# A change to a kernel

A Trainium2 kernel in Tile. Each change is traced through the code before it is run; then its result is given, and at the end why.

## The inputs

From the reference program:

~~~python
D_MODEL = 1024
BATCH = 1
SEQ = 512
DEPTH = 2
N_MEM = 256
N_A_LAYERS = DEPTH // 2
N_B_LAYERS = DEPTH - N_A_LAYERS
QBLOCK = 128
TOK_HEADS = 12
HEAD_DIM = 64
MEM_HEADS = 4
MEM_HEAD_DIM = 64
TOK_WIDTH = TOK_HEADS * HEAD_DIM
MEM_WIDTH = MEM_HEADS * MEM_HEAD_DIM
MIX_WIDTH = TOK_WIDTH + MEM_WIDTH
MLA_Q_RANK = 256
MLA_KV_RANK = 128
MLA_NOPE = 64
MLA_ROPE = 32
MLA_V = HEAD_DIM
ROPE_THETA = 10000.0
MLA_IN = MLA_Q_RANK + MLA_KV_RANK + MLA_ROPE + MEM_WIDTH
NSA_GROUPS = 2
NSA_HPG = TOK_HEADS // NSA_GROUPS
NSA_BRANCHES = 3
CMP_LEN = 32
CMP_STRIDE = 16
CMP_HIDDEN = 256
SEL_LEN = 64
SEL_TOPK = 16
WINDOW = 512
NSA_IN = TOK_WIDTH + TOK_HEADS * NSA_BRANCHES + MEM_WIDTH
NSA_KV = NSA_BRANCHES * 2 * NSA_GROUPS * HEAD_DIM
D_FF = 2816
DN_ALPHA = (2 * DEPTH) ** 0.25
DN_BETA = (8 * DEPTH) ** -0.25
LN_EPS = 1e-5
RMS_EPS = 1e-6
NEG = -1e30
FORCE_BONUS = 1e4
kernel_name = "yoco_mla_nsa_macaron_deepnorm_mem"
_drawn_inputs = setup_inputs
def setup_inputs(seed: int = 0) -> dict:
    key = jax.random.key(seed)
    ks = jax.random.split(key, 20)
    def nrm(k, shape, fan_in, gain=1.0):
        return jax.random.normal(k, shape, jnp.float32) * (gain * fan_in ** -0.5)
    def gain(k, shape):
        return 1.0 + 0.02 * jax.random.normal(k, shape, jnp.float32)
    return {
        "x": jax.random.normal(ks[0], (BATCH, SEQ, D_MODEL), jnp.float32),
        "mem": jax.random.normal(ks[1], (BATCH, N_MEM, D_MODEL), jnp.float32),
        "ln_g": gain(ks[2], (DEPTH, 3, D_MODEL)),
        "ln_b": 0.02 * jax.random.normal(ks[3], (DEPTH, 3, D_MODEL), jnp.float32),
        "ffn_w_gu": nrm(ks[4], (DEPTH, 2, D_MODEL, 2 * D_FF), D_MODEL),
        "ffn_w_down": nrm(ks[5], (DEPTH, 2, D_FF, D_MODEL), D_FF, DN_BETA),
        "w_mem_kv": nrm(ks[6], (DEPTH, D_MODEL, 2 * MEM_WIDTH), D_MODEL),
        "w_out": nrm(ks[7], (DEPTH, MIX_WIDTH, D_MODEL), MIX_WIDTH, DN_BETA),
        "mla_w_in": nrm(ks[8], (N_A_LAYERS, D_MODEL, MLA_IN), D_MODEL),
        "mla_q_norm_g": gain(ks[9], (N_A_LAYERS, MLA_Q_RANK)),
        "mla_kv_norm_g": gain(ks[10], (N_A_LAYERS, MLA_KV_RANK)),
        "mla_w_uq": nrm(ks[11], (N_A_LAYERS, MLA_Q_RANK, TOK_HEADS * (MLA_NOPE + MLA_ROPE)), MLA_Q_RANK),
        "mla_w_ukv": nrm(ks[12], (N_A_LAYERS, MLA_KV_RANK, TOK_HEADS * (MLA_NOPE + MLA_V)), MLA_KV_RANK),
        "nsa_w_in": nrm(ks[13], (N_B_LAYERS, D_MODEL, NSA_IN), D_MODEL),
        "nsa_w_kv": nrm(ks[14], (D_MODEL, NSA_KV), D_MODEL),
        "cmp_pos": 0.1 * jax.random.normal(ks[15], (2, CMP_LEN, HEAD_DIM), jnp.float32),
        "cmp_w1": nrm(ks[16], (2, CMP_LEN * HEAD_DIM, CMP_HIDDEN), CMP_LEN * HEAD_DIM),
        "cmp_b1": 0.02 * jax.random.normal(ks[17], (2, CMP_HIDDEN), jnp.float32),
        "cmp_w2": nrm(ks[18], (2, CMP_HIDDEN, HEAD_DIM), CMP_HIDDEN),
    }
def setup_inputs(seed=0):
    import zlib
    import numpy as np
    out = dict(_drawn_inputs(seed))
    spreads = {}
    factors = {'mla_q_norm_g': 8.0,
     'mla_kv_norm_g': 8.0,
     'cmp_pos': 5.886,
     'cmp_b1': 28.247,
     'mem': 3.036,
     'w_mem_kv': 2.87}
    for name, (base, spread) in spreads.items():
        noise = np.random.default_rng([zlib.crc32(name.encode()), seed]).standard_normal(out[name].shape)
        drawn = base * np.exp(spread * noise) if base else spread * noise
        out[name] = __import__('jax').numpy.asarray(drawn.astype(out[name].dtype))
    for name, factor in factors.items():
        out[name] = (out[name] * factor).astype(out[name].dtype)
    return out
~~~

## The kernel

This version passes the check below. Parts that the changes do not touch are left out, as marked.

~~~python
import math
from contextlib import ExitStack
import numpy as np
import concourse.bass as bass
import concourse.tile as tile
from concourse import mybir
from concourse._compat import with_exitstack
F32 = mybir.dt.float32
F32R = mybir.dt.float32r
BF16 = mybir.dt.bfloat16
AF = mybir.ActivationFunctionType
ALU = mybir.AluOpType
AX = mybir.AxisListType
PSUM = bass.MemoryType.PSUM
P = 128
T = 512
D = 1024
NT = 4
NKT = 8
NFF = 22
HEADS = 12
NPAIR = 6
ALPHA = 4.0 ** 0.25
LN_EPS = 1e-5
# ... lines 25 to 31 stand in the diff
def _unit_order():
    order = []
    def ffn(l, f, s):
        for m0, n in GROUPS:
            for m in range(m0, m0 + n):
                for g in range(2):
                    order.append(("gu", (l, f, m, g), 1024, s))
# ... lines 39 to 73 left out
def tile_trunk(ctx: ExitStack, tc, a: dict, out):
    nc = tc.nc
    order = _unit_order()
    const = ctx.enter_context(tc.tile_pool(name="const", bufs=1))
# ... lines 78 to 81 left out
    class W:
        pos = 0
# ... lines 84 to 89 left out
    def prep():
# ... lines 91 to 104 left out
        eng = nc.gpsimd if W.scope is None else nc.vector
# ... lines 106 to 115 left out
    def ahead(look):
        while W.done < len(order) and W.done <= W.pos + look:
            s = order[W.done][3]
            if s is not None and s != W.scope and not (W.scope is None and W.early < 3):
                break
            if s is not None and W.scope is None:
                W.early += 1
            prep()
    def split(hi, lo, src, scale=None, eng=None):
        eng = eng or nc.vector
        if scale is None:
            nc.scalar.copy(hi, src)
            eng.tensor_tensor(lo, src, hi.bitcast(F32), op=ALU.subtract)
        else:
            nc.scalar.mul(hi, src, scale)
            nc.vector.scalar_tensor_tensor(lo, src, scale, hi.bitcast(F32),
                                           op0=ALU.mult, op1=ALU.subtract)
    def zero(t):
        nc.vector.memset(t.bitcast(F32), 0.0)
    cst = const.tile([P, 400], F32, name="cst")
# ... lines 136 to 149 stand in the diff
    class PS:
        pass
    def psum_pool(side, name):
        old = getattr(PS, side + "_st", None)
        if old is not None:
            old.close()
        st = ExitStack()
        pool = st.enter_context(tc.tile_pool(name=f"{name}_{side}", bufs=1, space=PSUM, side=side,
                                             reuse_waits="tile"))
        setattr(PS, side, pool)
        setattr(PS, side + "_st", st)
    def bank(i):
        i %= 8
        return (PS.left if i < 5 else PS.right).tile([P, 512], F32, tag=f"b{i}", name="bank")
    def stile():
# ... lines 165 to 174 stand in the diff
        return PS.right.tile([P, 512], F32, tag="o", name="o")
    def open_f(scope):
        F.st = ExitStack()
        F.xp = F.st.enter_context(tc.tile_pool(name=f"xp{scope}", bufs=1, reuse_waits="tile"))
        W.extra = F.st.enter_context(tc.tile_pool(name=f"wx{scope}", bufs=3, reuse_waits="tile"))
        F.sm = F.st.enter_context(tc.tile_pool(name=f"sm{scope}", bufs=2, reuse_waits="tile"))
        F.x = [F.xp.tile([P, D], F32, name=f"x{t}") for t in range(NT)]
# ... lines 182 to 188 left out
    def right_pool(name, bufs=1):
        st = ExitStack()
        pool = st.enter_context(tc.tile_pool(name=name, bufs=bufs, side="right", reuse_waits="tile"))
        return st, pool
    def load_gb(l, i):
        F.g = F.xp.tile([P, D], F32, tag="g", name="g")
        F.b = F.xp.tile([P, D], F32, tag="b", name="b")
# ... lines 196 to 198 left out
        F.xhi = F.xp.tile([P, NKT, T], F32R, tag="xhi", name="xhi")
        F.xlo = F.xp.tile([P, NKT, T], F32R, tag="xlo", name="xlo")
    def residual(t, ps, first, last):
        st = F.sm.tile([P, 4], F32, name="st") if last else None
# ... lines 203 to 208 left out
    def norm_tile(t, st, spill=None, final=False):
# ... lines 210 to 213 left out
        nc.scalar.activation(junk, x, AF.Square, bias=nmu, accum_out=ss)
        nc.vector.scalar_tensor_tensor(x, x, nmu, F.g, op0=ALU.add, op1=ALU.mult)
        nc.vector.tensor_scalar(ss, ss, 1.0 / D, LN_EPS, op0=ALU.mult, op1=ALU.add)
        nc.gpsimd.tensor_tensor(rstd, ss, mhalf[:, 0:1], op=ALU.pow)
        nc.vector.scalar_tensor_tensor(x, x, rstd, F.b, op0=ALU.mult, op1=ALU.add)
# ... lines 219 to 231 left out
    def mm3(ps, ahi, alo, bhi, blo, first, last):
        nc.tensor.matmul(ps, lhsT=ahi, rhs=bhi, start=first, stop=False)
        nc.tensor.matmul(ps, lhsT=ahi, rhs=blo, start=False, stop=False)
        nc.tensor.matmul(ps, lhsT=alo, rhs=bhi, start=False, stop=last)
# ... lines 236 to 263 left out
    def ffn(l, f, i, halves, spill=None, final=False, mid=None, hook=None):
        hst, hp = right_pool(f"h{l}{f}")
        load_gb(l, i)
        for gi, (m0, n) in enumerate(GROUPS):
# ... lines 268 to 289 left out
            for j in range(j0, n):
                pp = []
# ... lines 292 to 297 left out
            last = gi == len(GROUPS) - 1
            if gi == 2 and mid is not None:
                mid()
            def on_tile(t, ps):
                st = residual(t, ps, gi == 0, last)
# ... lines 303 to 313 left out
        M.st, M.mp = right_pool("memp")
# ... lines 315 to 320 left out
    def memory_kv():
        mhi, mlo, mp = M.hi, M.lo, M.mp
        for l in range(2):
            kv = mp.tile([P, 1024], F32, name="kv", bufs=1)
# ... lines 325 to 332 left out
            for j in range(2):
                ps = bank(2 + j)
                js = slice(j * P, (j + 1) * P)
# ... lines 336 to 341 left out
        M.st.close()
    def flipped(pget, js, par, eng):
        tb = ttile()
        for c, (j, i) in enumerate(js):
            nc.tensor.transpose(tb[:, c * P:(c + 1) * P], pget(i, j), ident)
        n = len(js) * P
# ... lines 348 to 368 stand in the diff
        F.kv = kv = F.mp.tile([P, 1024], F32, tag="mx1", name="mkv")
        nc.sync.dma_start(kv, m_dram[l])
        F.qm = [mix_tile(5), mix_tile(4)]
        F.km = [mix_tile(3), mix_tile(2)]
        for pr in range(2):
            km = F.km[pr]
            nc.gpsimd.memset(km[0:64, :, 256:512].bitcast(F32), 0.0)
            nc.gpsimd.memset(km[64:128, :, 0:256].bitcast(F32), 0.0)
# ... lines 377 to 425 stand in the diff
            for g in list(live):
                try:
                    next(g)
                except StopIteration:
                    live.remove(g)
    def mla_in(cT):
        tst, tp = right_pool("mtmp", 2)
# ... lines 433 to 476 left out
    def mla_heads(cT):
        st = ExitStack()
        hp = st.enter_context(tc.tile_pool(name="mh", bufs=1, reuse_waits="tile"))
        F.pt = hp
# ... lines 481 to 487 left out
        uv, uk, uq, qts, pbuf = [], [], {}, {}, {}
        def vproj(t):
            if not uv:
                uv.append(unit("wuv", (), 2))
            whi, wlo = uv[0]
            q = slice(t * P, (t + 1) * P)
            for g in range(2):
                p = jtile()
                c = slice(g * 384, g * 384 + 384)
# ... lines 497 to 513 stand in the diff
                if not uk:
                    uk.append(unit("wuk", (), 1))
                p = jtile()
                c = slice(pr * P, (pr + 1) * P)
                mm3(p, uk[0][0][:, c], uk[0][1][:, c], cT[:, 0, 2, :], cT[:, 1, 2, :], True, True)
                for e in range(2):
                    r = slice(64 * e, 64 * e + 64)
                    k = kx[e][pr % 2]
                    split(k[r, 0, :], k[r, 1, :], p[r, :])
                if pr % 2 == 0:
                    uq[0] = unit("wuq", (pr // 2,), 1)
                yield
            p = jtile()
            for k in range(2):
                o = ((pr % 2) * 2 + par) * 256 + k * P
                mm3(p, uq[0][0][:, o:o + P], uq[0][1][:, o:o + P], cT[:, 0, k, :], cT[:, 1, k, :],
                    k == 0, k == 1)
# ... lines 531 to 552 stand in the diff
                q = slice(i * P, (i + 1) * P)
                n = (i + 1) * P
                nk = max(n, 256)
                po = pp[:, P_OFF[i]:P_OFF[i] + n]
                mm3(s[:, :nk], qt[:, 0, q], qt[:, 1, q], k[:, 0, :nk], k[:, 1, :nk], True, False)
# ... lines 558 to 585 stand in the diff
    def shared_pool():
        S.st = ExitStack()
        sp = S.st.enter_context(tc.tile_pool(name="shared", bufs=1, reuse_waits="tile"))
# ... lines 589 to 597 stand in the diff
        nc.scalar.copy(S.ko[0:64, 1, :], alk[0:64, :])
        pos = zp.tile([P, 2, 16], F32, name="pos")
        nc.gpsimd.dma_start(pos, a["cpos"])
        b1 = zp.tile([64, 2, 256], F32, name="b1")
        nc.gpsimd.dma_start(b1, a["cmp_b1"].to_broadcast([64, 2, 256]))
        ws = [unit("wkf", (i,), 4) for i in range(4)]
        ps = [bank(i) for i in range(4)]
# ... lines 605 to 608 left out
        for j in range(2):
# ... lines 610 to 615 left out
            for e in range(2):
# ... lines 617 to 620 left out
                nc.vector.tensor_tensor(zf[:, :, :, 0:31], win,
                                        pos[:, j, 8 * e:8 * e + 8, None, None].to_broadcast([P, 8, 2, 31]),
                                        op=ALU.add)
                zv = zh[:, :, 8 * e:8 * e + 8, :].rearrange("p s a (g n) -> p s a g n", g=2)
                split(zv[:, 0], zv[:, 1], zf)
# ... lines 626 to 636 stand in the diff
            q = slice(t * P, (t + 1) * P)
            for k in range(NKT):
                hi, lo = wv[k // 4]
                c = slice(k % 4 * 256, k % 4 * 256 + 256)
                mm3(p[:, 0:256], F.xhi[:, k, q], F.xlo[:, k, q], hi[:, c], lo[:, c], k == 0, k == NKT - 1)
            nc.scalar.copy(S.v[:, t], p[:, 0:256].rearrange("p (r d) -> p r d", r=2))
        for j in range(2):
# ... lines 644 to 666 left out
            p = bank(4 + j)
            for k in range(2):
                w = slice(k * P, (k + 1) * P)
                if j == 0:
                    mm3(p[:, 0:64], hi[:, w], lo[:, w], hT[:, 0, k, :], hT[:, 1, k, :], k == 0, k == 1)
# ... lines 672 to 685 stand in the diff
        def gates_qmem(t):
            ps = bank(t)
            q = slice(t * P, (t + 1) * P)
            for k in range(NKT):
                hi, lo = ws[k // 3]
# ... lines 691 to 697 stand in the diff
                nc.tensor.transpose(pt[:, b * P:(b + 1) * P], c[:, b * P:(b + 1) * P], ident)
# ... lines 699 to 705 stand in the diff
        for i in range(3):
# ... lines 707 to 848 stand in the diff
        m = F.mix[MIXORDER[k]]
        return m[:, 0, t * P:(t + 1) * P], m[:, 1, t * P:(t + 1) * P]
    def out_early(l):
        F.wo, F.acc = [], {t: pair(t) for t in range(2)}
        for k in range(NOUT):
            F.wo.append(unit("wo", (l, MIXORDER[k]), NOUT - 1 - k))
            for t in range(2):
                prod(F.acc[t], F.wo[k], out_lhs(k, t), k == 0, False)
                yield
    def out_proj(l):
# ... lines 859 to 865 left out
        def on_tile(t, ps):
            st = residual(t, ps, True, True)
# ... lines 868 to 875 left out
    sst, sp = right_pool("x0")
# ... lines 877 to 891 left out
    F.mix = {}
    mst, F.mp = right_pool("mix0")
# ... lines 894 to 911 left out
    zst.close()
    F.mix = {}
    mst, F.mp = right_pool("mix1")
# ... lines 915 to 926 stand in the diff
    out_proj(1)
    mst.close()
    ffn(1, 1, 2, True, final=True)
    close_f()
    S.st.close()
    PS.left_st.close()
    PS.right_st.close()
    assert W.pos == len(order)
def _slopes(n):
    def pow2(k):
        s = 2.0 ** (-8.0 / k)
        return [s ** (i + 1) for i in range(k)]
    c = 2 ** math.floor(math.log2(n))
    return np.asarray(pow2(c) + pow2(2 * c)[0::2][:n - c], np.float32)
def _round12(v):
    m, e = np.frexp(np.asarray(v, np.float64))
    return np.ldexp(np.round(m * 4096.0) / 4096.0, e)
def _constants():
    f = np.float32
    c = {}
    cst = np.zeros((P, 400), f)
# ... lines 948 to 957 stand in the diff
    freq = (f(10000.0) ** (-np.arange(16, dtype=f) / f(16))).astype(f)
    ang = (np.arange(T, dtype=f)[:, None] * freq[None, :]).astype(f)
    co, si = np.cos(ang.astype(np.float64)), np.sin(ang.astype(np.float64))
    rope = np.zeros((P, 2, NT, 32), f)
    ct = np.concatenate([co, co], 1).reshape(NT, P, 32).transpose(1, 0, 2)
    sn = np.concatenate([-si, si], 1).reshape(NT, P, 32).transpose(1, 0, 2)
    rope[:, 0], rope[:, 1] = ct, sn
    c["rope"] = rope
    sc = 96.0 ** -0.5
    cs = np.zeros((P, 2, T), f)
    cosr = np.concatenate([co, co], 1).T * sc
    sinr = np.concatenate([-si, si], 1).T * sc
    cs[0:64, 0] = sc
    cs[64:96, 0], cs[96:128, 0] = cosr, sinr
    cs[0:32, 1], cs[32:64, 1] = cosr, sinr
# ... lines 973 to 982 stand in the diff
        for r in range(4):
            alk[base + r] = pos - (128 * r + 64)
        alk[base + 4:base + 6] = 1.0
        alk[base + 6:base + 12] = alk[base:base + 6]
# ... lines 987 to 1004 stand in the diff
    o = {}
    x = g["x"][0]
    o["x"] = x.reshape(NT, P, D)
    o["xT"] = x.T.reshape(2, 4, P, 2, 256).transpose(3, 0, 2, 1, 4)
    o["memT"] = g["mem"][0].T.reshape(NKT, P, 256).transpose(1, 0, 2)
# ... lines 1010 to 1030 left out
    nope, x1, x2 = wq[..., 0:64], wq[..., 64:80], wq[..., 80:96]
# ... lines 1032 to 1041 left out
    kv = g["nsa_w_kv"].reshape(8, P, 3, 2, P)
# ... lines 1043 to 1066 left out
~~~

## The check

Each version is built for the chip and then run in the instruction-level simulator with its race detector on. The run must end, and the outputs must be finite and agree with the reference within bounds. A version can fail by a data race, a semaphore race, a deadlock, NaN or inf, wrong values, a read of memory that it has not written, or a refusal by the build. The simulator fills memory that was never written with NaN and refuses most reads of bytes that still belong to an earlier tile. Tile gives a tile its slot at its first write; tiles of one tag take their slots in the order in which the code first writes them, while other ready work may be reordered; a deadlock over slots is found when the kernel is built.

## Change 1, to the kernel above

~~~diff
--- before.py
+++ after.py
@@ -25,7 +25,7 @@
 RMS_EPS = 1e-6
 NEG = -1e30
 GROUPS = ((0, 6), (6, 6), (12, 4), (16, 6))
-NKEY = 32 + 1024
+NKEY = 1024
 MIXORDER = (6, 7, 0, 1, 2, 3, 4, 5)
 P_OFF = (0, 128, 384, 768)
 GELU_C = math.sqrt(2.0 / math.pi)
@@ -136,14 +136,12 @@
     nc.gpsimd.dma_start(cst, a["cst"])
     ident = cst[:, 0:128]
     valid = cst[:, 384:385]
-    cbf = const.tile([P, 512], BF16, name="cbf")
+    cbf = const.tile([P, 384], BF16, name="cbf")
     nc.vector.tensor_copy(cbf[:, 0:256], cst[:, 0:256])
     nc.vector.tensor_copy(cbf[:, 256:384], cst[:, 128:256])
-    nc.vector.tensor_copy(cbf[:, 384:512], cst[:, 256:384])
     identb = cbf[:, 0:128]
     maskb = cbf[:, 128:256]
     maskb2 = cbf[:, 128:384]
-    cmaskb = cbf[:, 384:512]
     mhalf = cst[:, 385:387]
     class F:
         pass
@@ -165,10 +163,10 @@
         return PS.left.tile([P, 512], F32, tag="s", name="s", bufs=3)
     def jtile():
         return PS.left.tile([P, 512], F32, tag="j", name="j", bufs=2)
-    def s3tile():
-        return PS.left.tile([P, 1536], F32, tag="s3", name="s3")
     def s2tile():
-        return PS.left.tile([P, 1024], F32, tag="s2", name="s2")
+        return PS.left.tile([P, 1024], F32, tag="s2", name="s2", bufs=2)
+    def s1tile():
+        return PS.left.tile([P, 512], F32, tag="s1", name="s1")
     def ttile():
         return PS.right.tile([P, 512], F32, tag="t", name="tb", bufs=2)
     def otile():
@@ -348,21 +346,26 @@
         pt = F.pt.tile([P, T], F32, tag=f"pt{par}", name="pt", bufs=2)
         (nc.scalar.copy if eng else nc.vector.tensor_copy)(pt[:, :n], tb[:, :n])
         return pt
-    def causal_values(pget, v, first, last, fine, acts):
-        groups = (([(0, 0), (0, 1), (0, 2), (0, 3)], ((0, 0, 512, 0),)),
-                  ([(1, 1), (1, 2), (1, 3)], ((1, 0, 384, 128),)),
-                  ([(2, 2), (2, 3), (3, 3)], ((2, 0, 256, 256), (3, 256, 384, 384))))
-        for g, (js, segs) in enumerate(groups):
-            pts = []
-            for e in range(2):
-                pts.append(flipped(lambda i, j: pget(e, i, j), js, e, acts[g][e]))
-                if fine and not e:
-                    yield
-            yield
-            for j, c0, c1, q0 in segs:
-                for e in range(2):
-                    nc.tensor.matmul(F.o[64 * e:64 * e + 64, q0:512], lhsT=v(e, j), rhs=pts[e][:, c0:c1],
-                                     start=first and j == 0, stop=last and j == 3)
+    GROUPS_J = (([(0, 0), (0, 1), (0, 2), (0, 3)], ((0, 0, 512, 0),)),
+                ([(1, 1), (1, 2), (1, 3)], ((1, 0, 384, 128),)),
+                ([(2, 2), (2, 3), (3, 3)], ((2, 0, 256, 256), (3, 256, 384, 384))))
+    def causal_values(schedule, branches, pget, v, last, eng):
+        groups = [(r, js, segs) for r in range(branches) for js, segs in GROUPS_J]
+        pts = {}
+        for n, part in enumerate(schedule):
+            if n:
+                yield
+            for word in part.split():
+                g = int(word[1:])
+                r, js, segs = groups[g]
+                if word[0] in "ab":
+                    e = "ab".index(word[0])
+                    pts[g, e] = flipped(lambda i, j: pget(e, r, i, j), js, e, eng(g, e))
+                    continue
+                for j, c0, c1, q0 in segs:
+                    for e in range(2):
+                        nc.tensor.matmul(F.o[64 * e:64 * e + 64, q0:512], lhsT=v(e, r, j), rhs=pts[g, e][:, c0:c1],
+                                         start=r == 0 and j == 0, stop=last and r == branches - 1 and j == 3)
     def mix_tile(k):
         return F.mp.tile([P, 2, T], F32R, tag=f"mx{k}", name="mix")
     def memory_operands(l):
@@ -377,49 +380,62 @@
             for r, c in ((0, 0), (64, 256)):
                 split(km[r:r + 64, 0, c:c + 256], km[r:r + 64, 1, c:c + 256],
                       kv[r:r + 64, pr * 256:pr * 256 + 256])
-    def memory_scores(u, pp, nm, rs, stile):
-        pr, par = divmod(u, 2)
-        c = slice(par * 256, par * 256 + 256)
-        for g in stile():
-            s, i0, n = g
-            for i in range(i0, i0 + n):
-                q = slice(i * P, (i + 1) * P)
-                mm3(s[:, (i - i0) * 256:(i - i0 + 1) * 256], F.qm[pr][:, 0, q], F.qm[pr][:, 1, q],
-                    F.km[pr][:, 0, c], F.km[pr][:, 1, c], True, True)
-            sv = s[:, 0:n * 256].rearrange("p (i m) -> p i m", m=256)
-            nc.vector.tensor_reduce(nm[:, i0:i0 + n], sv, axis=AX.X, op=ALU.max, negate=True)
-            for i in range(i0, i0 + n):
-                nc.scalar.activation(pp[:, i * 256:(i + 1) * 256], sv[:, i - i0, :], AF.Exp,
-                                     bias=nm[:, i:i + 1], accum_out=rs[:, i:i + 1])
+    def memory_scores(tile):
+        F.pm = []
+        for u in range(4):
+            pr, par = divmod(u, 2)
+            c = slice(par * 256, par * 256 + 256)
+            pp = F.mp.tile([P, NT, 256], F32, tag=("mx6", "mx7", "mx0", "mx3")[u], name="pm")
+            nm = F.mp.tile([P, NT], F32, tag="nm", name="nm", bufs=2)
+            rs = F.mp.tile([P, NT], F32, tag="rs", name="rs", bufs=2)
+            for g in range(2):
+                s = tile(2 * u + g)
+                g2 = slice(2 * g, 2 * g + 2)
+                for i in range(2):
+                    q = slice((2 * g + i) * P, (2 * g + i + 1) * P)
+                    mm3(s[:, i * 256:(i + 1) * 256], F.qm[pr][:, 0, q], F.qm[pr][:, 1, q],
+                        F.km[pr][:, 0, c], F.km[pr][:, 1, c], True, True)
+                sv = s.rearrange("p (i m) -> p i m", m=256)
+                nc.vector.tensor_reduce(nm[:, g2], sv, axis=AX.X, op=ALU.max, negate=True)
+                for i in range(2):
+                    t = 2 * g + i
+                    nc.scalar.activation(pp[:, t], sv[:, i], AF.Exp, bias=nm[:, t:t + 1], accum_out=rs[:, t:t + 1])
+                if not g:
+                    yield
+            nc.vector.reciprocal(rs, rs)
+            nc.gpsimd.tensor_tensor(pp, pp, rs[:, :, None].to_broadcast([P, NT, 256]), op=ALU.mult)
+            F.pm.append(pp)
             yield
-        nc.vector.reciprocal(rs[:, 0:NT], rs[:, 0:NT])
-        pv = pp[:, 0:1024].rearrange("p (i m) -> p i m", m=256)
-        nc.gpsimd.tensor_tensor(pv, pv, rs[:, 0:NT, None].to_broadcast([P, NT, 256]), op=ALU.mult)
-    def memory_values(pr, pps):
-        F.o = otile()
-        for j in range(2):
-            pts = []
-            for e in range(2):
-                pts.append(flipped(lambda i, j: pps[e][:, i * 256 + j * P:i * 256 + (j + 1) * P],
-                                   [(j, i) for i in range(NT)], e, e))
+    def memory_values():
+        for pr in range(2):
+            F.o = otile()
+            for j in range(2):
+                pts = []
+                for e in range(2):
+                    pts.append(flipped(lambda i, j: F.pm[2 * pr + e][:, i, j * P:(j + 1) * P],
+                                       [(j, i) for i in range(NT)], e, e))
                 yield
-            for e in range(2):
-                c = 512 + j * 256 + (2 * pr + e) * 64
-                nc.tensor.matmul(F.o[64 * e:64 * e + 64, :], lhsT=F.kv[:, c:c + 64], rhs=pts[e],
-                                 start=j == 0, stop=j == 1)
-        put_mix(6 + pr)
+                for e in range(2):
+                    c = 512 + j * 256 + (2 * pr + e) * 64
+                    nc.tensor.matmul(F.o[64 * e:64 * e + 64, :], lhsT=F.kv[:, c:c + 64], rhs=pts[e],
+                                     start=j == 0, stop=j == 1)
+            put_mix(6 + pr)
     def put_mix(k):
         m = mix_tile(k)
         F.mix[k] = m
         split(m[:, 0, :], m[:, 1, :], F.o)
-    def pipeline(stage0, stage1, stage2, tail):
-        n = 2 + NPAIR
-        for k in range(n + 1):
-            gens = [st(v) for st, v in ((stage1, k), (stage2, k - 1)) if 0 <= v < n] + [stage0(k)]
-            if k == n:
-                psum_pool("left", "out")
-                gens.append(tail())
-            run_all(*gens)
+    def paced(n, gen):
+        for _ in range(n):
+            next(gen, None)
+            yield
+        for _ in gen:
+            pass
+    def pipeline(scores, others, values, tail):
+        for _ in scores:
+            next(others, None)
+            next(values, None)
+        psum_pool("left", "out")
+        run_all(values, tail, others)
     def run_all(*gens):
         live = list(gens)
         while live:
@@ -497,17 +513,19 @@
                 mm3(p[:, 0:384], cT[:, 0, 2, q], cT[:, 1, 2, q], whi[:, c], wlo[:, c], True, True)
                 (nc.vector.tensor_copy if g else nc.scalar.copy)(va[:, t, c], p[:, 0:384])
                 yield
-        def stage0(k):
-            if k == 0:
-                for t in range(NT):
-                    yield from vproj(t)
-            elif k < 2 + NPAIR:
-                for e in range(2):
-                    if k < 1 + NPAIR:
-                        yield from project(2 * (k - 1) + e)
-            else:
-                ahead(2)
-                yield
+        def others():
+            for t in range(NT):
+                yield from vproj(t)
+                if t > 1:
+                    yield from project(t - 2)
+            for u in range(2, HEADS):
+                if u % 2 == 0:
+                    yield
+                    yield
+                yield from project(u)
+                if u % 2:
+                    yield
+                    yield
         def project(u):
             pr, par = divmod(u, 2)
             if par == 0:
@@ -531,22 +549,16 @@
             f = hp.tile([P, T], F32, tag="f", name="f", bufs=2)
             qt = hp.tile([P, 2, T], F32R, tag="qt", name="qt", bufs=4)
             nc.vector.tensor_tensor(f, p, cs[:, par, :], op=ALU.mult)
-            split(qt[:, 0, :], qt[:, 1, :], f, eng=nc.gpsimd)
+            split(qt[:, 0, :], qt[:, 1, :], f, eng=nc.vector if u < 2 else nc.gpsimd)
             qts[u] = qt
             yield
-        def stage1(pr):
-            for u in (2 * pr, 2 * pr + 1):
-                yield from head(u)
         def head(u):
             nm = hp.tile([P, NT], F32, tag="nm", name="nm", bufs=3)
             rs = hp.tile([P, NT], F32, tag="rs", name="rs", bufs=3)
-            pp = hp.tile([P, 1280], F32, tag="p", name="pp", bufs=4)
+            pp = hp.tile([P, 1280], F32, tag="p", name="pp", bufs=5)
             pbuf[u] = pp
-            if u < 4:
-                yield from memory_scores(u, pp, nm, rs, lambda: ((stile(), i, 2) for i in (0, 2)))
-                return
-            pr, par = divmod(u - 4, 2)
-            qt = qts.pop(u - 4)
+            pr, par = divmod(u, 2)
+            qt = qts.pop(u)
             k = kx[par][pr % 2]
             for i in (3, 2, 1, 0):
                 s = stile()
@@ -558,28 +570,34 @@
                 nc.tensor.matmul(s[:, i * P:n], lhsT=identb, rhs=maskb, start=False, stop=True)
                 nc.vector.tensor_reduce(nm[:, i:i + 1], s[:, :n], axis=AX.X, op=ALU.max, negate=True)
                 nc.scalar.activation(po, s[:, :n], AF.Exp, bias=nm[:, i:i + 1], accum_out=rs[:, i:i + 1])
+                if i in (2, 0):
+                    nc.vector.tensor_scalar(rs[:, i:i + 2], rs[:, i:i + 2], 1e-30, None, op0=ALU.max)
+                    nc.vector.reciprocal(rs[:, i:i + 2], rs[:, i:i + 2])
+                    for t in (i, i + 1):
+                        po = pp[:, P_OFF[t]:P_OFF[t] + (t + 1) * P]
+                        nc.gpsimd.tensor_tensor(po, po, rs[:, t:t + 1].to_broadcast([P, (t + 1) * P]), op=ALU.mult)
                 yield
-            nc.vector.tensor_scalar(rs, rs, 1e-30, None, op0=ALU.max)
-            nc.vector.reciprocal(rs, rs)
-            for i in (0, 1, 2, 3):
-                po = pp[:, P_OFF[i]:P_OFF[i] + (i + 1) * P]
-                nc.gpsimd.tensor_tensor(po, po, rs[:, i:i + 1].to_broadcast([P, (i + 1) * P]), op=ALU.mult)
-        def stage2(pr):
+        def values(pr):
             pps = [pbuf.pop(2 * pr), pbuf.pop(2 * pr + 1)]
-            yield
-            yield
-            if pr < 2:
-                yield from memory_values(pr, pps)
-                return
-            pr -= 2
             F.o = otile()
-            def pget(e, i, j):
+            def pget(e, r, i, j):
                 return pps[e][:, P_OFF[i] + j * P:P_OFF[i] + (j + 1) * P]
-            def v(e, j):
+            def v(e, r, j):
                 return va[:, j, (2 * pr + e) * 64:(2 * pr + e) * 64 + 64]
-            yield from causal_values(pget, v, True, True, True, ((1, 0), (1, 0), (1, 0)))
+            yield from causal_values(SCHED, 1, pget, v, True, lambda g, e: (g + e) % 2)
             put_mix(pr)
-        pipeline(stage0, stage1, stage2, lambda: out_early(0))
+        SCHED = ("a0", "b0", "", "x0 a1", "b1", "x1 a2", "b2", "", "x2")
+        def scores():
+            yield from memory_scores(lambda n: stile())
+            for u in range(HEADS):
+                yield from head(u)
+        def all_values():
+            for _ in range(6):
+                yield
+            yield from paced(12, memory_values())
+            for pr in range(NPAIR):
+                yield from values(pr)
+        pipeline(scores(), others(), all_values(), out_early(0))
         st.close()
     class S:
         pass
@@ -589,9 +607,11 @@
         S.ke = sp.tile([P, 2, NKEY], F32R, name="ke")
         S.ko = sp.tile([P, 2, NKEY], F32R, name="ko")
         S.v = sp.tile([P, NT, 2, P], F32, name="sv")
-        S.vc = sp.tile([P, 2, P], F32R, name="svc")
+        S.kc = sp.tile([P, 2, 2, P], F32R, name="skc")
+        S.vc = sp.tile([P, 2, P], F32, name="svc")
     def shared_kv(zp):
-        nc.gpsimd.memset(S.vc.bitcast(F32), 0.0)
+        nc.gpsimd.memset(S.kc.bitcast(F32), 0.0)
+        nc.gpsimd.memset(S.vc, 0.0)
         alk = zp.tile([P, NKEY], F32, tag="z2", name="alk")
         nc.gpsimd.dma_start(alk, a["alk"])
         nc.scalar.copy(S.ke[64:128, 1, :], alk[64:128, :])
@@ -626,11 +646,11 @@
             zz.append(zh)
         for r in range(2):
             for t, rows in ((S.ke, slice(0, 64)), (S.ko, slice(64, 128))):
-                kv = t[rows, :, 32:NKEY].rearrange("p s (b r k) -> p s r b k", r=2, k=P)
+                kv = t[rows].rearrange("p s (b r k) -> p s r b k", r=2, k=P)
                 src = ps[2 + r][rows, :].rearrange("p (b k) -> p b k", k=P)
                 split(kv[:, 0, r], kv[:, 1, r], src)
-        nc.sync.dma_start(S.ke[64:128, 0, 32:].bitcast(F32), S.ke[0:64, 0, 32:].bitcast(F32))
-        nc.sync.dma_start(S.ko[0:64, 0, 32:].bitcast(F32), S.ko[64:128, 0, 32:].bitcast(F32))
+        nc.sync.dma_start(S.ke[64:128, 0].bitcast(F32), S.ke[0:64, 0].bitcast(F32))
+        nc.sync.dma_start(S.ko[0:64, 0].bitcast(F32), S.ko[64:128, 0].bitcast(F32))
         wv = [unit("wvv", (i,), 4) for i in range(2)]
         for t in range(NT):
             p = bank(4 + t)
@@ -672,14 +692,42 @@
                 else:
                     mm3(p[0:64, 0:128], hT[:, 0, k, :], hT[:, 1, k, :], hi[:, w], lo[:, w], k == 0, k == 1)
             if j == 0:
-                split(S.ke[0:64, 0, 0:32], S.ke[0:64, 1, 0:32], p[0:64, 0:32])
-                split(S.ko[64:128, 0, 0:32], S.ko[64:128, 1, 0:32], p[64:128, 32:64])
-                nc.sync.dma_start(S.ke[64:128, 0, 0:32].bitcast(F32), S.ke[0:64, 0, 0:32].bitcast(F32))
-                nc.sync.dma_start(S.ko[0:64, 0, 0:32].bitcast(F32), S.ko[64:128, 0, 0:32].bitcast(F32))
+                for v in range(2):
+                    for e in range(2):
+                        r, c, n = slice(64 * e, 64 * e + 64), slice(64 * v + 32 * e, 64 * v + 32 * e + 32), 32 * e
+                        split(S.kc[r, v, 0, c], S.kc[r, v, 1, c], p[r, n:n + 32])
             else:
-                split(S.vc[0:32, 0, 0:64], S.vc[0:32, 1, 0:64], p[0:32, 0:64])
-                split(S.vc[32:64, 0, 64:128], S.vc[32:64, 1, 64:128], p[32:64, 64:128])
-    def nsa_in(gt, qf):
+                for v in range(2):
+                    for e in range(2):
+                        r, c = 64 * v + 32 * e, slice(64 * e, 64 * e + 64)
+                        nc.scalar.copy(S.vc[r:r + 32, v, c], p[32 * e:32 * e + 32, c])
+    def block_scores(g, qf, ps, pool, tag, bufs=1):
+        for v in range(2):
+            mm3(ps, S.kc[:, v, 0], S.kc[:, v, 1], qf[:, 2 * g + v, 0], qf[:, 2 * g + v, 1], v == 0, v == 1)
+        ct = pool.tile([P, T], F32, tag=tag, name="ct", bufs=bufs)
+        nc.scalar.copy(ct, ps)
+        return ct
+    def block_softmax(g, ct, gt, pc, tb, pool, tag, tp, bufs=1):
+        al = pool.tile([P, T], F32, tag=tag, name="al", bufs=bufs)
+        nc.sync.dma_start(al, a["alc"][g])
+        for i in range(NT):
+            nc.tensor.transpose(tb[:, i * P:(i + 1) * P], ct[:, i * P:(i + 1) * P], ident)
+        sc = pc[:, g].rearrange("p t s n -> p (t s) n")
+        m = tp.tile([P, 16], F32, name="m")
+        r = tp.tile([P, NT, 2, 2], F32, name="r")
+        nc.vector.tensor_tensor(pc[:, g].rearrange("p t s n -> p (t s n)"), tb, al, op=ALU.add)
+        nc.vector.tensor_reduce(m, sc, axis=AX.X, op=ALU.max, negate=True)
+        nc.vector.tensor_tensor(sc, sc, m[:, :, None].to_broadcast([P, 16, 32]), op=ALU.add)
+        nc.scalar.activation(pc[:, g], pc[:, g], AF.Exp)
+        rf = r.rearrange("p t v e -> p (t v e)")
+        nc.vector.tensor_reduce(rf, sc, axis=AX.X, op=ALU.add)
+        gv = gt.rearrange("p t (e h b) -> p t h e b", e=2, h=NPAIR)[:, :, 2 * g:2 * g + 2, :, 0]
+        nc.vector.tensor_scalar(rf, rf, 1e-30, None, op0=ALU.max)
+        nc.vector.tensor_tensor(r, r, gv, op=ALU.mult)
+        nc.vector.reciprocal(rf, rf)
+        nc.vector.tensor_scalar(rf[:, 0:4], rf[:, 0:4], valid, None, op0=ALU.mult)
+        nc.vector.tensor_tensor(sc, sc, rf[:, :, None].to_broadcast([P, 16, 32]), op=ALU.mult)
+    def nsa_in(gt, qf, pc):
         tst, tp = right_pool("ntmp", 2)
         ws = [unit("wgq", (i,), 5 - i) for i in range(3)]
         wq = [unit("wq", (i,), 2 - i) for i in range(3)]
@@ -691,7 +739,7 @@
                 c = slice(k % 3 * 292, k % 3 * 292 + 292)
                 mm3(ps[:, 0:292], F.xhi[:, k, q], F.xlo[:, k, q], hi[:, c], lo[:, c], k == 0, k == NKT - 1)
             nc.scalar.activation(gt[:, t, :], ps[:, 0:36], AF.Exp, scale=-1.0)
-            c = tp.tile([P, 256], F32, name="c")
+            c = F.xp.tile([P, 256], F32, tag=("g", "b")[t % 2], name="c")
             nc.scalar.copy(c, ps[:, 36:292])
             pt = bank(4 + t)
             for b in range(2):
@@ -699,7 +747,7 @@
             for b in range(2):
                 split(F.qm[b][:, 0, q], F.qm[b][:, 1, q], pt[:, b * P:(b + 1) * P], scale=0.125)
         def q_out(i, p):
-            nc.scalar.mul(qf[:, i, :], p, 0.125)
+            split(qf[:, i, 0, :], qf[:, i, 1, :], p, scale=0.125)
         gates_qmem(0)
         gates_qmem(1)
         pq = [bank(i) for i in (0, 1, 4)]
@@ -707,142 +755,115 @@
             feature_major(wq[i], pq[i], 0, 256)
         gates_qmem(2)
         gates_qmem(3)
+        nc.vector.tensor_scalar(gt, gt, 1.0, None, op0=ALU.add)
+        scores = memory_scores(lambda n: bank(5 + n % 3))
         for i in range(3):
             feature_major(wq[i], pq[i], 256, 512)
             q_out(i, pq[i])
+            next(scores)
+            next(scores)
         for i in range(3, NPAIR):
             p = bank(i - 1)
             feature_major(unit("wq", (i,), 2), p, 0, T)
             q_out(i, p)
-        nc.vector.tensor_scalar(gt, gt, 1.0, None, op0=ALU.add)
+            if i == 3:
+                for _ in scores:
+                    pass
+            else:
+                block_softmax(i - 4, ct, gt, pc, bank(6), F.xp, f"x{i - 2}", tp)
+            if i < 5:
+                ct = block_scores(i - 3, qf, bank(5), F.xp, "g")
         tst.close()
-    def nsa_heads(gt, qf):
+    def nsa_heads(gt, qf, pc):
         st = ExitStack()
         hp = st.enter_context(tc.tile_pool(name="nh", bufs=1, reuse_waits="tile"))
         F.pt = hp
-        qx = [[hp.tile([P, 2, T], F32R, name=f"q{e}{i}") for i in range(2)] for e in ("e", "o")]
-        ptc = hp.tile([P, 2, T], F32R, name="ptc")
-        ali = hp.tile([72, 2, T], F32R, name="ali")
-        alf = hp.tile([72, 2, T], F32, tag="p", name="alf", bufs=4)
-        nc.sync.dma_start(alf, a["alq"])
-        nc.scalar.copy(ali, alf)
-        pbuf, cbuf = {}, {}
-        for k in range(2):
-            nc.gpsimd.memset(qx[0][k][64:128, 1].bitcast(F32), 0.0)
-            nc.gpsimd.memset(qx[1][k][0:64, 1].bitcast(F32), 0.0)
-        def stage0(k):
-            if k < 2:
-                query(k)
-            elif 3 <= k < 1 + NPAIR:
-                query(k - 1)
-            elif k == 2 + NPAIR:
-                ahead(2)
-            if k == 1:
-                nc.gpsimd.memset(ptc[64:128].bitcast(F32), 0.0)
-            yield
+        qx = [[hp.tile([P, 2, T], F32R, name=f"q{e}{i}") for e in ("e", "o")] for i in range(2)]
+        ptc = hp.tile([P, 3, T], F32, name="ptc")
+        pbuf = {}
+        def others():
+            for pr in range(1, NPAIR):
+                query(pr)
+                for _ in range(8):
+                    yield
+        def blocks():
+            for g in range(3):
+                tb = ttile()
+                for i in range(NT):
+                    nc.tensor.transpose(tb[:, i * P:(i + 1) * P], pc[:, g, i].rearrange("p s n -> p (s n)"), ident)
+                nc.scalar.copy(ptc[:, g], tb)
+                yield
         def query(pr):
-            qh = hp.tile([P, T], F32R, tag="qh", name="qh", bufs=2)
-            ql = hp.tile([P, T], F32R, tag="ql", name="ql", bufs=2)
-            split(qh, ql, qf[:, pr, :], eng=nc.gpsimd)
+            q = qf[:, pr].bitcast(F32)
             for e in range(2):
-                qt = qx[e][pr % 2].bitcast(F32)
+                qt = qx[pr % 2][e].bitcast(F32)
                 r, o = (slice(64 * e, 64 * e + 64), slice(64 - 64 * e, 128 - 64 * e))
-                nc.sync.dma_start(qt[r, 0, :], qh[r].bitcast(F32))
-                nc.sync.dma_start(qt[r, 1, :], qh[r].bitcast(F32))
-                nc.sync.dma_start(qt[o, 0, :], ql[r].bitcast(F32))
-                r0, hh = 64 - 64 * e, (pr + 6 * e) * 6
-                for i in range(2):
-                    nc.sync.dma_start(qt[r0 + 6 * i:r0 + 6 * i + 6, 1, :], ali[hh:hh + 6, i, :].bitcast(F32))
-        def stage1(pr):
-            for u in (2 * pr, 2 * pr + 1):
-                yield from head(u)
+                n = 64 if pr < 2 else 12
+                nc.sync.dma_start(qx[pr % 2][e][o.start:o.start + n, 1, :], a["alq"][pr + 6 * e, 0:n].bitcast(F32R))
+                nc.sync.dma_start(qt[r, :, :], q[r, 0:1, :].to_broadcast([64, 2, T]))
+                nc.sync.dma_start(qt[o, 0, :], q[r, 1, :])
         def weigh(rs, gi):
             nc.vector.scalar_tensor_tensor(rs, rs, 1e-30, gi, op0=ALU.max, op1=ALU.mult)
             nc.vector.reciprocal(rs, rs)
         def head(u):
-            nm = hp.tile([P, NT, 3], F32, tag="nm", name="nm", bufs=3)
-            rs = hp.tile([P, NT, 3], F32, tag="rs", name="rs", bufs=3)
-            pp = hp.tile([P, 2560], F32, tag="p", name="pp", bufs=4)
+            nm = hp.tile([P, NT, 2], F32, tag="nm", name="nm", bufs=3)
+            rs = hp.tile([P, NT, 2], F32, tag="rs", name="rs", bufs=3)
+            pp = hp.tile([P, 2560], F32, tag="p", name="pp", bufs=5)
             pbuf[u] = pp
-            if u < 4:
-                nv, rv = (x.rearrange("p i b -> p (i b)") for x in (nm, rs))
-                s = s2tile() if u % 2 else s3tile()
-                yield from memory_scores(u, pp, nv, rv, lambda: ((s, 0, 4),))
-                return
-            pr, par = divmod(u - 4, 2)
+            pr, par = divmod(u, 2)
             h = pr + 6 * par
-            if par == 0:
-                cbuf[pr] = hp.tile([P, NT, 64], F32, tag="pc", name="pc", bufs=2)
-            qt = qx[par][pr % 2]
+            qt = qx[pr % 2][par]
             kt = (S.ke, S.ko)[par]
-            pc = cbuf[pr][:, :, par * 32:par * 32 + 32]
-            for i in (3, 2, 0, 1):
-                s = s3tile() if i in (3, 0) else s2tile()
+            for i in (3, 2, 1, 0):
+                s = s1tile() if i == 1 else s2tile()
                 q = slice(i * P, (i + 1) * P)
-                cm = cmaskb[:, i * 32:(i + 1) * 32]
-                for b in range(3):
-                    c0 = 0 if b == 0 else 288 + (b - 1) * 512
-                    c1 = min(288 + b * 512, 288 + i * 256)
-                    if c1 <= c0:
-                        continue
-                    so = s[:, 224 + c0:224 + c1]
-                    diag = 288 + (i - 1) * 256
-                    here = c0 <= diag < c1 or (i == 0)
-                    nc.tensor.matmul(so, lhsT=qt[:, 0, q], rhs=kt[:, 0, c0:c1], start=True, stop=False)
-                    nc.tensor.matmul(so, lhsT=qt[:, 1, q], rhs=kt[:, 1, c0:c1], start=False,
-                                     stop=not (here or b == 0))
-                    if b == 0:
-                        nc.tensor.matmul(s[:, 224:256], lhsT=identb, rhs=cm, start=False, stop=i > 0)
-                        if i == 0:
-                            nc.tensor.matmul(s[:, 256:512], lhsT=identb, rhs=maskb2, start=False, stop=True)
-                    elif here:
-                        nc.tensor.matmul(s[:, 256 + i * 256:512 + i * 256], lhsT=identb, rhs=maskb2,
-                                         start=False, stop=True)
                 n = (i + 1) * P
-                sv = s[:, 256:512 + i * 256].rearrange("p (b r k) -> p r b k", r=2, k=P)
+                for c0 in range(0, 2 * n, 512):
+                    c1 = min(c0 + 512, 2 * n)
+                    for x in range(2):
+                        nc.tensor.matmul(s[:, c0:c1], lhsT=qt[:, x, q], rhs=kt[:, x, c0:c1],
+                                         start=x == 0, stop=x == 1 and c1 < 2 * n)
+                nc.tensor.matmul(s[:, 2 * n - 256:2 * n], lhsT=identb, rhs=maskb2, start=False, stop=True)
+                sv = s[:, 0:2 * n].rearrange("p (b r k) -> p r b k", r=2, k=P)
                 po = pp[:, 2 * P_OFF[i]:2 * P_OFF[i] + 2 * n].rearrange("p (r b k) -> p r b k", r=2, k=P)
-                nc.vector.tensor_reduce(nm[:, i, 0:1], s[:, 224:256], axis=AX.X, op=ALU.max, negate=True)
-                nc.vector.tensor_reduce(nm[:, i, 1:3], sv, axis=AX.XY, op=ALU.max, negate=True)
-                nc.vector.tensor_scalar(pc[:, i, :], s[:, 224:256], nm[:, i, 0:1], None, op0=ALU.add)
+                nc.vector.tensor_reduce(nm[:, i], sv, axis=AX.XY, op=ALU.max, negate=True)
                 for r in range(2):
                     nc.scalar.activation(po[:, r], sv[:, r], AF.Exp,
-                                         bias=nm[:, i, 1 + r:2 + r], accum_out=rs[:, i, 1 + r:2 + r])
-                if i in (2, 1):
-                    weigh(rs[:, i // 2 * 2:i // 2 * 2 + 2, 1:3], gt[:, i // 2 * 2:i // 2 * 2 + 2, 3 * h + 1:3 * h + 3])
+                                         bias=nm[:, i, r:r + 1], accum_out=rs[:, i, r:r + 1])
+                if i in (2, 0):
+                    weigh(rs[:, i // 2 * 2:i // 2 * 2 + 2], gt[:, i // 2 * 2:i // 2 * 2 + 2, 3 * h + 1:3 * h + 3])
                     for ii in (i // 2 * 2, i // 2 * 2 + 1):
                         n = (ii + 1) * P
                         po = pp[:, 2 * P_OFF[ii]:2 * P_OFF[ii] + 2 * n].rearrange("p (r k) -> p r k", r=2)
-                        nc.gpsimd.tensor_tensor(po, po, rs[:, ii, 1:3, None].to_broadcast([P, 2, n]), op=ALU.mult)
+                        nc.gpsimd.tensor_tensor(po, po, rs[:, ii, :, None].to_broadcast([P, 2, n]), op=ALU.mult)
                 yield
-            nc.scalar.activation(pc, pc, AF.Exp)
-            nc.vector.tensor_reduce(rs[:, :, 0], pc, axis=AX.X, op=ALU.add)
-            weigh(rs[:, :, 0], gt[:, :, 3 * h])
-            nc.vector.tensor_scalar(rs[:, 0, 0:1], rs[:, 0, 0:1], valid, None, op0=ALU.mult)
-            nc.vector.tensor_tensor(pc, pc, rs[:, :, 0:1].to_broadcast([P, NT, 32]), op=ALU.mult)
-        def stage2(pr):
+        def values(pr):
             pps = [pbuf.pop(2 * pr), pbuf.pop(2 * pr + 1)]
+            F.o = otile()
+            def pget(e, r, i, j):
+                o = 2 * P_OFF[i] + r * (i + 1) * P + j * P
+                return pps[e][:, o:o + P]
+            def v(e, r, j):
+                return S.v[:, j, r, 64 * e:64 * e + 64]
+            yield from causal_values(SCHED, 2, pget, v, False, lambda g, e: (g + e) % 2)
+            nc.tensor.matmul(F.o, lhsT=S.vc[:, pr % 2], rhs=ptc[:, pr // 2], start=False, stop=True)
+            put_mix(pr)
+        query(0)
+        SCHED = ("a0 b0", "a1 x0", "b1 a2", "x1 b2", "x2 a3 b3", "a4 x3", "b4 a5", "x4 b5", "x5")
+        def first():
+            ct = block_scores(2, qf, ttile(), hp, "pt0", 2)
+            yield from memory_values()
+            block_softmax(2, ct, gt, pc, ttile(), hp, "pt1", hp, 2)
             yield
-            yield
-            if pr < 2:
-                yield from memory_values(pr, pps)
-                return
-            pr -= 2
-            F.o = otile()
-            for r in range(2):
-                def pget(e, i, j):
-                    o = 2 * P_OFF[i] + r * (i + 1) * P + j * P
-                    return pps[e][:, o:o + P]
-                def v(e, j):
-                    return S.v[:, j, r, 64 * e:64 * e + 64]
-                yield from causal_values(pget, v, r == 0, False, False, ((1, 0), (1, 0), (1, 0)))
-            tb = ttile()
-            pc = cbuf.pop(pr)
-            for i in range(NT):
-                nc.tensor.transpose(tb[0:64, i * P:(i + 1) * P], pc[:, i, :], ident)
-            split(ptc[0:64, 0, :], ptc[0:64, 1, :], tb[0:64, :])
-            mm3(F.o, S.vc[:, 0, :], S.vc[:, 1, :], ptc[:, 0, :], ptc[:, 1, :], False, True)
-            put_mix(pr)
-        pipeline(stage0, stage1, stage2, lambda: out_early(1))
+            yield from blocks()
+        def scores():
+            for u in range(HEADS):
+                yield from head(u)
+        def all_values():
+            yield from paced(10, first())
+            for pr in range(NPAIR):
+                yield from values(pr)
+        pipeline(scores(), others(), all_values(), out_early(1))
         st.close()
     NOUT = 3
     def out_lhs(k, t):
@@ -915,12 +936,13 @@
     memory_operands(1)
     ast, ap = right_pool("ain1")
     gt = ap.tile([P, NT, 36], F32, name="gt")
-    qf = ap.tile([P, NPAIR, T], F32, name="qf")
-    nsa_in(gt, qf)
+    qf = ap.tile([P, NPAIR, 2, T], F32R, name="qf")
+    pc = ap.tile([P, 3, NT, 4, 32], F32, name="pc")
+    nsa_in(gt, qf, pc)
     close_f()
     for side in ("left", "right"):
         psum_pool(side, "h1")
-    nsa_heads(gt, qf)
+    nsa_heads(gt, qf, pc)
     psum_pool("right", "f2")
     ast.close()
     open_f(2)
@@ -948,10 +970,6 @@
     cst[:, 0:128] = np.eye(P)
     i = np.arange(P)
     cst[:, 128:256] = np.where(i[None, :] <= i[:, None], 0.0, NEG)
-    n = np.arange(32)
-    for t in range(NT):
-        ok = (16 * n[None, :] + 31 <= 128 * t + i[:, None]) & (n[None, :] < 31)
-        cst[:, 256 + 32 * t:288 + 32 * t] = np.where(ok, 0.0, NEG)
     cst[:, 384] = (i >= 31)
     cst[:, 385:387] = -0.5
     c["cst"] = cst
@@ -973,10 +991,9 @@
     cs[64:128, 1] = sc
     c["cs"] = cs
     pos = np.zeros(NKEY)
-    pos[0:31] = 16 * np.arange(31) + 15.5
     for j in range(NT):
         for r in range(2):
-            o = 32 + 256 * j + 128 * r
+            o = 256 * j + 128 * r
             pos[o:o + 128] = 128 * j + np.arange(128)
     alk = np.zeros((P, NKEY), f)
     for base in (0, 64):
@@ -987,18 +1004,23 @@
     c["alk"] = alk
     m = _slopes(HEADS).astype(np.float64)
     tq = np.arange(T)
-    alq = np.zeros((HEADS, 6, 2, T), f)
+    alq = np.zeros((HEADS, 64, T), f)
     for h in range(HEADS):
         mh = _round12(m[h])
         for r in range(4):
-            alq[h, r, 0] = np.where(tq // 128 == r, mh, 0.0)
-            alq[h, r, 1] = np.where(tq // 128 == r, m[h] - mh, 0.0)
+            alq[h, r] = np.where(tq // 128 == r, mh, 0.0)
+            alq[h, 6 + r] = np.where(tq // 128 == r, m[h] - mh, 0.0)
         v = -m[h] * (tq - (128 * (tq // 128) + 64.0))
         v1 = _round12(v)
         v2 = _round12(v - v1)
-        alq[h, 4, 0], alq[h, 4, 1] = v1, v2
-        alq[h, 5, 0] = _round12(v - v1 - v2)
-    c["alq"] = alq.reshape(72, 2, T)
+        alq[h, 4], alq[h, 10] = v1, v2
+        alq[h, 5] = _round12(v - v1 - v2)
+    n = np.arange(32, dtype=f)
+    dist = tq.astype(f)[:, None] - (n[None, :] * f(16.0) + f(15.5))
+    ok = (16 * n[None, :] + 31 <= tq[:, None]) & (n[None, :] < 31)
+    alc = np.where(ok[:, None, :], -_slopes(HEADS)[None, :, None] * dist[:, None, :], f(NEG)).astype(f)
+    c["alc"] = alc.reshape(NT, P, 2, 3, 2, 32).transpose(3, 1, 0, 4, 2, 5).reshape(3, P, T)
+    c["alq"] = alq
     return c
 def _layout(inp):
     g = {k: np.asarray(v) for k, v in inp.items()}
~~~

### Trace

1. The hunks in order:
 - `NKEY` drops from 1056 to 1024.
 - `cbf` shrinks to 384 columns and `cmaskb` goes.
 - PSUM tags: `s3` goes, `s2` gets bufs 2, and `s1` is new.
 - `causal_values` becomes schedule-driven.
 - `memory_scores` and `memory_values` keep their probabilities in tags mx6, mx7, mx0, mx3 of `F.mp`.
 - `pipeline` is re-paced.
 - MLA: `others`, `pp` with bufs 5, per-half weighing.
 - `S.kc` is new and `S.vc` becomes F32.
 - `block_scores` and `block_softmax` are new.
 - `qf` becomes an F32R hi/lo pair, and `pc` is new.
 - `query` loads `alq` straight from DRAM.
 - Constants: `alc` is new and `alq` becomes [12, 64, 512].

2. PSUM. In `nsa_heads` the left side has two `s2tile` slots of 4096 bytes (2 banks each, 4 in all) and one `s1` bank, 5 together. The right side has `t` twice and `o` once, 3. The sum is 8 of 8. MLA has `s` 3 + `j` 2 + 3 = 8. A score row for i=3 is 1024 columns, which fits `s2`. For i=1, 2n=512 fits `s1`. Each matmul spans at most 512 columns inside one bank. This closes.

3. Accumulation in the NSA head. For i=3 the chunks are 0:512 and 512:1024, and each starts with `start=x == 0`. The first stops at x=1; the second is closed by the mask matmul on 768:1024. For i=0 the one chunk 0:256 is also the mask's range. The flags are sound.

4. MLA pace: does `head(u)` run before `qts[u]` exists? `memory_scores` yields 8 times, so head 0 begins on score trip 9. After 8 trips `others` has given vproj(0), (1), (2), two yields each, and both yields of `project(0)`; the eighth follows `qts[u] = qt`. Head 1 starts on trip 13; `project(1)` yields on trip 11. Head 2 starts on trip 17; `project(2)` ends on 15. Each later pair takes 7 `others` trips against 8 score trips, so the projections stay ahead.

5. Do they get too far ahead for `kx[e][pr % 2]`? `project(4)` rewrites set 0 on trip 21, and heads 0 and 1 ended on 16. `project(10)` rewrites set 1 on trip 42, and heads 6 and 7 ended on 40. For `qt` with bufs 4, `project(11)` comes around trip 44 with 8 to 11 live, which is four. It fits.

6. `pp` with bufs 5 in MLA: values(pr) starts on trip 19+8pr and ends on 27+8pr. Head 2pr+4 opens on 25+8pr, making five live, and head 2pr+5 on 29+8pr, after the release. In NSA, values(pr) runs from trip 11+8pr to 19+8pr, with heads opening on 17+8pr and 21+8pr. Neither needs six, so there is no slot cycle here.

7. Do the `pm` tiles in mix tags trample operands? `F.km[0]` holds mx3 and is read only for u=0 and 1; u=3 takes mx3 after those reads. `put_mix(6)` reuses mx6 only after pair 0's values have read pm[0] and pm[1]. mx0 and mx3 are retaken by `put_mix(0)` and `put_mix(3)` after `memory_values` ends. All are 4096 bytes. Program order closes it.

8. Compressed keys and values. `S.kc` is zeroed whole, then both v copies get rows 64e, columns 64v+32e. `block_scores` sums v=0 and v=1 with one start and one stop, giving rows (v, e, n). `pc` is ordered (t, s, n) and transposes back to rows 64v+32e+n. `S.vc[r:r + 32, v, c]` uses r = 64v+32e, with zeros elsewhere, so `lhsT=S.vc[:, pr % 2]` picks one pair. The copy into it moves from PSUM partition 32e to SBUF partition 64v+32e; both are quadrant starts, and the Trainium skill does not say that a ScalarE input and output must share partitions.

9. `block_softmax`: `tb` plus `al` has one PSUM input, as VectorE allows. Sums are clamped, multiplied by gates (`gt` is already 1+exp before use), inverted, and zeroed for tile 0's invalid rows by `valid`. All finite. `al` is written by DMA before the add.

10. Does `ct` in tag `pt0` block `memory_values`? It holds one of two slots until `block_softmax`; allocation is from free slots, so the other keeps serving. No cycle is shown.

11. Query contents. Rows `r` get hi twice and rows `o` plane 0 get lo, against keys hi, lo and hi. For pr 0 and 1, n=64 fills all rows of `o` in plane 1, which replaces the removed memset; later pairs rewrite only 12 rows. `alq` rows 6+r, 10 and 11 match `alk[base + 6:base + 12]`. Every byte is written. Query(2) rewrites set 0 on trip 9, after heads 0 and 1.

12. Is each DMA in `query` legal on its queue? Two write `qt = qx[pr % 2][e].bitcast(F32)` from `q = qf[:, pr].bitcast(F32)`: F32 to F32, a plain copy. The third is `nc.sync.dma_start(qx[pr % 2][e][o.start:o.start + n, 1, :], a["alq"][pr + 6 * e, 0:n].bitcast(F32R))`. Here the destination is the raw tile, allocated `F32R`, and the source is bitcast to F32R. The names agree, so it looks like a plain copy.

13. The Trainium skill's DMA page, "SWDGE vs HWDGE vs iDMA", says otherwise. A float32r source is read as float32, so a float32r destination always counts as a cast. Casting is tied to the GpSimd queue, and that split is enforced at build time. This DMA is issued from `nc.sync`, the hardware path. The bitcast on the source does not help, because it is read as float32 anyway. Every other printed DMA into an F32R tile, such as `S.ke[64:128, 0].bitcast(F32)`, views the destination as F32; this one does not. The first call is `query(0)` in `nsa_heads`, on every build.

14. The remaining new DMA, `al` from `a["alc"][g]`, goes F32 to F32 and is [128, 512] on both sides. `ct` and `c` borrow tags `g`, `b`, x2 and x3 of `F.xp`; the last readers of x2 and x3 are in left-out lines, but Tile orders slot reuse.

15. Weighing: schedule, slots, PSUM and arithmetic hold on paper. The one definite conflict is the F32R destination on the sync queue, met while the kernel is built and before any simulation. The doubt left is whether the builder treats two equal F32R views as no cast, against the skill's statement. The forecast is a build refusal.

Verdict before the run: the build refuses it (chance of passing: 27 in 100).

### Result

The version was refused by the build.

~~~text
ValueError: only gpsimd can initiate dmas that cast (dtypes that differ, or float32r to float32r), but attempted to cast in_=AP(tensor=DRamTensorHandle(name='in_alq', shape=VecI64([12, 64, 512]), dtype=dt.float32r, base_partition=0, manual_sbuf_range=None, manual_base_name=None, donated_from=None), offset=0, ap=[[512, 64], [1, 512]], const_val=None, runtime_checks=(), dep_tracking_offset=None) to out=AP(tensor=Tile(name='qe0_10769', shape=VecI64([128, 2, 512]), dtype=dt.float32r, base_partition=0, manual_sbuf_range=None, manual_base_name=None, donated_from=None), offset=66048, ap=[[1024, 64], [1, 512]], const_val=None, runtime_checks=(), dep_tracking_offset=None)
  line 1086, in kernel: tile_trunk(tc, aps, out)
  line 945, in tile_trunk: nsa_heads(gt, qf, pc)
  line 851, in nsa_heads: query(0)
  line 802, in query: nc.sync.dma_start(qx[pr % 2][e][o.start:o.start + n, 1, :], a["alq"][pr + 6 * e, 0:n].bitcast(F32R))
~~~

## Trying a fix

Step 13 found this fault. The message's `out` is tile `qe0`, shape [128, 2, 512], dtype float32r; its `in_` is `in_alq`, viewed as float32r. `query(0)` issues it from `nc.sync`, so a plain F32 view on both sides, as `qt` gives, is needed.

~~~diff
--- before.py
+++ after.py
@@ -800,5 +800,5 @@
                 r, o = (slice(64 * e, 64 * e + 64), slice(64 - 64 * e, 128 - 64 * e))
                 n = 64 if pr < 2 else 12
-                nc.sync.dma_start(qx[pr % 2][e][o.start:o.start + n, 1, :], a["alq"][pr + 6 * e, 0:n].bitcast(F32R))
+                nc.sync.dma_start(qt[o.start:o.start + n, 1, :], a["alq"][pr + 6 * e, 0:n])
                 nc.sync.dma_start(qt[r, :, :], q[r, 0:1, :].to_broadcast([64, 2, T]))
                 nc.sync.dma_start(qt[o, 0, :], q[r, 1, :])
~~~

Both sides are now F32, like the neighbouring copies through `qt`, so the queue sees no cast and the same rows and bytes are written. The slope remainders in rows 6 to 9 keep few bits, so dropping the old rounding copy should not hurt accuracy. The refusal came early in `nsa_heads`, so later slots, SBUF space and values are still untried; the counts in the trace hold, which favours a pass. Chance of passing: 80 in 100.

The patched version was refused by the build.

~~~text
DOES NOT COMPILE: [INTERNAL_ERROR] [NCC_INLA001] Unhandled exception with message: === BIR verification failed ===
Reason: Instruction output is consumed by FP32r matmult I-10784 but is not rounded to FP32r
Instruction: I-10774
Opcode: DMACopy
Instruction Source: (DMACopy: I-10774)Source Kernel "kernel:"File "kernel.py",line 802
Output index: 0
Argument AP:
Access Pattern: [[1024,64],[1,512]]
Offset: 66048
Memory Location: {qe0_10769}@SB<0,79296>(128x4096)#Internal DebugInfo: <qe0_10769||[128, 2, 512]>
[cut]
~~~

### A second try, on top of the first

The first fault is gone: the `nc.sync` DMA is no longer refused as a cast. The first patch fell short, because its F32 view did not round the slope rows. The message names the DMACopy at line 802 into `qe0`, [[1024,64],[1,512]] at offset 66048: partition 64 times 1024, plus 512, so plane 1 of rows 64 to 127. An FP32r matmul consumes those rows, in `head` through `qt[:, x, q]`. Before change 1, `nc.scalar.copy(ali, alf)` rounded the slopes and the DMAs moved rounded data; the change deleted that copy. The neighbouring DMAs read `qf`, which `split` wrote as F32R. A repair has to write these rows from a compute engine with F32R output. Tags `pt0` and `pt1` have two [P, T] slots each, so staging there costs no SBUF.

~~~diff
--- before.py
+++ after.py
@@ -800,5 +800,8 @@
                 r, o = (slice(64 * e, 64 * e + 64), slice(64 - 64 * e, 128 - 64 * e))
                 n = 64 if pr < 2 else 12
-                nc.sync.dma_start(qt[o.start:o.start + n, 1, :], a["alq"][pr + 6 * e, 0:n])
+                rows = slice(o.start, o.start + n)
+                alt = hp.tile([P, T], F32, tag=f"pt{e}", name="alt", bufs=2)
+                nc.sync.dma_start(alt[rows], a["alq"][pr + 6 * e, 0:n])
+                nc.scalar.copy(qx[pr % 2][e][rows, 1, :], alt[rows])
                 nc.sync.dma_start(qt[r, :, :], q[r, 0:1, :].to_broadcast([64, 2, T]))
                 nc.sync.dma_start(qt[o, 0, :], q[r, 1, :])
~~~

ScalarE now writes the rows as F32R, as the old code did for `ali`, and starts at partition 0 or 64. The new risk is a slot cycle in `pt0` or `pt1`. Queries come on trips 1, 9, 17 and so on; from trip 17 at most one `pt0` tile is live there, after step "a4 x3", so a slot is free and the copy releases it at once. Later verifier findings or wrong values remain untried. Chance of passing: 79 in 100.

The patched version passed the check.

The pass confirms that rounded slope rows and an uncast load satisfy the build, and that staging in `pt0` and `pt1` deadlocks no slots; the patched version was not run on a chip. The patch cures the fault for the check, and gives up the direct load for a ScalarE copy and shared slots. The first try's F32 views on both sides keep a sync DMA from being a cast, but they did not suffice. The second try's "has to write these rows from a compute engine" is too strong: before change 1, sync DMAs wrote these rows from `ali`, which ScalarE had rounded.

## Why change 1 failed

Two rules bear on the slope rows.

The first is in the first message, and the Trainium skill's DMA page agrees: a float32r destination always counts as a cast, even from a float32r source, and only the GpSimd queue may start a casting DMA. This is enforced when the kernel is built.

The second showed once the cast was gone. For the load of the slope rows, the message asks that the output an FP32r matmul reads be rounded to FP32r by the instruction that wrote it; before change 1 a plain copy between tiles passed too. Viewing the destination as F32 avoids the cast but rounds nothing on the load from DRAM.

Before the change, `nc.scalar.copy(ali, alf)` did the rounding, and the sync DMAs moved already rounded data with F32 views on both sides. Both rules were met. The change took the rounding copy away and loaded `alq` from DRAM on `nc.sync`. No view of that one DMA meets both rules, so the load and the rounding need separate instructions, or perhaps a casting DMA from GpSimd.

On a chip. The build refuses this version, so no program exists and nothing reaches a chip.

The trace in hindsight. The forecast was right. Steps 12 and 13 decided it: the first found the raw F32R destination, the second applied the rule that a float32r destination casts. Neither asked what rounds the slopes once `ali` is gone, and the first try met that rule.

Step 14 is false where it says "`ct` and `c` borrow tags `g`, `b`, x2 and x3": `c` takes `g` and `b`, `ct` takes `g`, and x2 and x3 go to `al`, through `f"x{i - 2}"` for i=4 and 5. Its closing on the last readers rested on left-out lines.

Step 10 rested on the builder's slot choice. The first build stopped at `query(0)`, before that code, but the patched version keeps `ct` in tag `pt0` and passed, so no slot cycle arises there.

The result settles step 15's doubt: two equal float32r views do count as a cast. Recounted, the trips and PSUM banks in steps 2 to 6 hold.

To carry over. When a change loads a DRAM constant straight into a float32r tile, check the issuing queue: a float32r destination counts as a cast even when the source is bitcast to float32r, so sync may not start it. A DMA with float32 views on both sides is not a cast, but it rounds nothing: it serves an FP32r matmul where its source is a tile already rounded to float32r, and not where it loads straight from an input in DRAM, as the first try did.
